# A change to a kernel

A Trainium2 kernel in raw Bass for eight cores. Each change is traced through the code before it is run; then its result is given, and at the end why.

## The inputs

From the reference program:

~~~python
D_MODEL = 1024
BATCH = 8
SEQ = 4096
DEPTH = 1
HEAD_DIM = 64
DIL_PAIRS = ((128, 1), (512, 4), (2048, 16))
DIL_HEADS_PER_GROUP = 4
DIL_HEADS = DIL_HEADS_PER_GROUP * len(DIL_PAIRS)
DIL_WIDTH = DIL_HEADS * HEAD_DIM
DIL_OUT = DIL_HEADS_PER_GROUP * HEAD_DIM
DIL_QBLOCK = 64
NA_HEADS = 8
NA_WIDTH = NA_HEADS * HEAD_DIM
GRID_W = 64
NA_KH_MAX = 8
NA_KW = 16
NA_QC = 16
NA_KC = NA_QC + NA_KW
N_EXPERTS = 16
EC_CAPACITY_FACTOR = 2
EXPERT_FF = 1024
ROPE_THETA = 10000.0
EPS = 1e-6
SPLIT_SIZES = (DIL_WIDTH, DIL_WIDTH, DIL_WIDTH, NA_WIDTH, NA_WIDTH, NA_WIDTH, D_MODEL, D_MODEL)
IN_COLS = sum(SPLIT_SIZES)
SPLIT_POINTS = tuple(sum(SPLIT_SIZES[:i + 1]) for i in range(len(SPLIT_SIZES) - 1))
def setup_inputs(seed: int = 0) -> dict:
    key = jax.random.key(seed)
    ks = jax.random.split(key, 16)
    f32 = jnp.float32
    def nrm(k, shape, scale):
        return jax.random.normal(k, shape, f32) * scale
    def gain(k, shape):
        return 1.0 + 0.05 * jax.random.normal(k, shape, f32)
    L = DEPTH
    return {
        'x': nrm(ks[0], (BATCH, SEQ, D_MODEL), 1.0),
        'norm1_g': gain(ks[1], (L, D_MODEL)),
        'w_in': nrm(ks[2], (L, D_MODEL, IN_COLS), D_MODEL ** -0.5),
        'dil_q_norm_g': gain(ks[3], (L, HEAD_DIM)),
        'dil_k_norm_g': gain(ks[4], (L, HEAD_DIM)),
        'na_q_norm_g': gain(ks[5], (L, HEAD_DIM)),
        'na_k_norm_g': gain(ks[6], (L, HEAD_DIM)),
        'na_rpb': nrm(ks[7], (L, NA_HEADS, 2 * NA_KH_MAX - 1, 2 * NA_KW - 1), 0.1),
        'w_dil_branch': nrm(ks[8], (L, DIL_OUT, D_MODEL), DIL_OUT ** -0.5),
        'w_na_branch': nrm(ks[9], (L, NA_WIDTH, D_MODEL), NA_WIDTH ** -0.5),
        'w_out': nrm(ks[10], (L, D_MODEL, D_MODEL), D_MODEL ** -0.5),
        'norm2_g': gain(ks[11], (L, D_MODEL)),
        'w_router': nrm(ks[12], (L, D_MODEL, N_EXPERTS), D_MODEL ** -0.5),
        'w_gate': nrm(ks[13], (L, N_EXPERTS, D_MODEL, EXPERT_FF), D_MODEL ** -0.5),
        'w_up': nrm(ks[14], (L, N_EXPERTS, D_MODEL, EXPERT_FF), D_MODEL ** -0.5),
        'w_down': nrm(ks[15], (L, N_EXPERTS, EXPERT_FF, D_MODEL), EXPERT_FF ** -0.5),
    }
~~~

## The kernel

This version passes the check below. Parts that the changes do not touch are left out, as marked.

~~~python
import itertools
import numpy as np
from contextlib import ExitStack
import concourse.bass as bass
import concourse.mybir as mybir
from concourse.bass_utils import run_bass_kernel_spmd
F32 = mybir.dt.float32
BF16 = mybir.dt.bfloat16
I32 = mybir.dt.int32
U32 = mybir.dt.uint32
AF = mybir.ActivationFunctionType
ALU = mybir.AluOpType
AX = mybir.AxisListType
S = 4096
D = 1024
NT = 32
EPS = 1e-6
NE = 16
CAP = 512
N_BISECT = 28
NA_ROW0 = [0] + [8 * i - 3 for i in range(1, 8)]
NA_NROW = [12] + [15] * 6 + [11]
NA_COL0 = [0, 9, 25, 41]
NA_NCOL = [24, 31, 31, 23]
NA_VAR = [0] + [1] * 6 + [2]
NA_VOFF = {}
# ... lines 27 to 31 left out
NA_ECOLS = _o
C_IDENT, C_BONES, C_RMAT, C_ONES, C_TRIU = 0, 128, 256, 384, 512
C_DMASK = 640
C_IOTA = C_DMASK + 512
C_RESET = C_IOTA + 512
C_TOK = C_RESET + 512
C_B8 = C_TOK + 64
C_SUM4 = C_B8 + 128
C_TOTAL = C_SUM4 + 16
def host_consts():
    c = np.zeros((128, C_TOTAL), np.float32)
    p = np.arange(128)
    c[:, C_IDENT:C_IDENT + 128] = np.eye(128)
    c[:, C_BONES:C_BONES + 128] = ((p[:, None] // 64) == (p[None, :] // 64)) / 64.0
    R = np.zeros((128, 128), np.float32)
    for i in range(128):
        if i % 64 < 32:
            R[i + 32, i] = -1.0
        else:
            R[i - 32, i] = 1.0
    c[:, C_RMAT:C_RMAT + 128] = R
    c[:, C_ONES:C_ONES + 128] = 1.0
    c[:, C_TRIU:C_TRIU + 128] = (p[:, None] < p[None, :])
    pk = p[:, None]
    q2 = np.arange(512)[None, :] % 256
    c[:, C_DMASK:C_DMASK + 512] = (((q2 >= pk) & (q2 - pk <= 128)) - 1.0) * 30000.0
    c[:, C_IOTA:C_IOTA + 512] = np.arange(512)[None, :]
    rs = np.ones(512, np.float32)
    rs[0::32] = 0.0
    c[:, C_RESET:C_RESET + 512] = rs[None, :]
    tok = np.arange(32)[None, :] * 128 + p[:, None]
    c[:, C_TOK:C_TOK + 32] = tok // 64
    c[:, C_TOK + 32:C_TOK + 64] = tok % 64
    c[:, C_B8:C_B8 + 128] = (p[:, None] // 8) == (p[None, :] // 8)
    c[:, C_SUM4:C_SUM4 + 16] = (p[:, None] % 32) == np.arange(16)[None, :]
    inv = (10000.0 ** (-np.arange(32, dtype=np.float32) / 32)).astype(np.float32)
    pos = np.arange(S, dtype=np.float32)
    ang = (pos[:, None] * inv[None, :]).astype(np.float32)
    cos = np.cos(ang).astype(np.float32).T
    sin = np.sin(ang).astype(np.float32).T
    cosT = np.tile(cos, (4, 1))
    sinT = np.tile(sin, (4, 1))
    negm = np.zeros((128, NA_ECOLS), np.float32)
    dri = np.zeros((128, NA_ECOLS), np.int64)
    dci = np.zeros((128, NA_ECOLS), np.int64)
    for m in range(4):
        for v, i in enumerate((0, 1, 7)):
            nr, ncol = NA_NROW[i], NA_NCOL[m]
            o = NA_VOFF[(v, m)]
            kr = (8 * i + p // 16)[:, None]
            kc = (16 * m + p % 16)[:, None]
            q = np.arange(nr * ncol)
            r = (NA_ROW0[i] + q // ncol)[None, :]
            qc = (NA_COL0[m] + q % ncol)[None, :]
            rs_ = np.clip(r - 4, 0, 56)
            ws = np.clip(qc - 8, 0, 48)
            valid = (kr >= rs_) & (kr < rs_ + 8) & (kc >= ws) & (kc < ws + 16)
            negm[:, o:o + nr * ncol] = (valid - 1.0) * 3750.0
            dri[:, o:o + nr * ncol] = np.clip(kr - r + 7, 0, 14)
            dci[:, o:o + nr * ncol] = np.clip(kc - qc + 15, 0, 30)
    return c, np.ascontiguousarray(cosT), np.ascontiguousarray(sinT), negm, dri, dci
W_SEGS = [('va', 1536, 768), ('qa', 0, 768), ('ka', 768, 768), ('qn', 2304, 512), ('kn', 2816, 512),
          ('vn', 3328, 512), ('ga', 3840, 1024), ('gn', 4864, 1024)]
QK_ROW = {'qa': 0, 'ka': 768, 'qn': 1536, 'kn': 2048}
V_COL = {'va': 0, 'vn': 768}
SG_ROW = {'ga': 0, 'gn': 1024}
GV_COL = {'qa': 0, 'ka': 1, 'qn': 2, 'kn': 3}
CW = 256
PRE = [1, 2, 3, 4, 6, 7, 9, 10, 12, 14]
def build_program():
    nc = bass.Bass("TRN2", target_bir_lowering=False)
    def din(name, shape, dt=F32):
        return nc.dram_tensor(name, list(shape), dt, kind="ExternalInput").ap()
    def dscr(name, shape, dt):
        return nc.dram_tensor(name, list(shape), dt, kind="Internal").ap()
# ... lines 107 to 123 left out
    out_d = nc.dram_tensor("out", [S, D], F32, kind="ExternalOutput").ap()
# ... lines 125 to 130 left out
    def sbuf(es, name, shape, dtype):
        uid[0] += 1
        return es.enter_context(nc.sbuf_tensor("sb%d_%s" % (uid[0], name), list(shape), dtype))
    def psum(es, name, shape, dtype):
        uid[0] += 1
        return es.enter_context(nc.psum_tensor("ps%d_%s" % (uid[0], name), list(shape), dtype))
    def sring(es, name, n, shape, dtype):
        return [sbuf(es, "%s%d" % (name, i), shape, dtype) for i in range(n)]
    def pring(es, name, n, shape, dtype):
        return [psum(es, "%s%d" % (name, i), shape, dtype) for i in range(n)]
    with ExitStack() as es:
        def sem(name):
            return es.enter_context(nc.semaphore(name))
        def sems(name, n):
            return [sem("%s%d" % (name, i)) for i in range(n)]
        cst = sbuf(es, "cst", [128, C_TOTAL], F32)
# ... lines 147 to 155 left out
        ident_f = cst[:, C_IDENT:C_IDENT + 128]
# ... lines 157 to 162 left out
        GD = [1, 4, 16]
        def expert_piece(x, j):
            src = (wg_d, wu_d, wg_d, wu_d, wd_d, wd_d)[j]
            hf = (0, 0, 1, 1, 0, 1)[j]
            return src[x].rearrange("(c p) f -> p c f", p=128)[:, 4 * hf:4 * hf + 4, :]
        def convert(e, k):
            n, m, c = k // 24, k % 24 // 8, k % 8
            e.dma_start(out=wcv_d[n, m, :, c, :], in_=(wg_d, wu_d, wd_d)[m][PRE[n], c * 128:(c + 1) * 128, :]).then_inc(cv_st, 16)
        N_CONV = 24 * len(PRE)
        conv_at = iter(range(N_CONV))
        def convert_next(e, n):
            for k in itertools.islice(conv_at, n):
                convert(e, k)
        NSTG, NVST = 8, 8
# ... lines 177 to 247 left out
        NB = len(itemsB)
# ... lines 249 to 278 left out
        def v_slot(n, j):
            return nvs[n] if j % 4 == 3 else nvs[n] + 1
        def v_stage(n, j):
            return vst[v_slot(n, j) % NVST][:, j % 4, :]
        def v_free(e, n, j):
            k = v_slot(n, j)
            if k > NVST:
                e.wait_ge(vst_st[k % NVST], 16 * ((k - 1) // NVST))
        def stage(n, tb):
            return stg[npair[n] % NSTG][:, (tb % 2) * 512:(tb % 2) * 512 + 512]
        def stg_free(e, n, tb):
            if tb % 2 == 0 and nst[n] > 1:
                e.wait_ge(stg_st[npair[n] % NSTG], 16 * (nst[n] - 1))
        def psA_free(e, n):
            _, ci, kd, a, b = itemsB[n]
            if kd == 'v' and a % 2 == 0:
                e.wait_ge(b_vact, nv_act[n])
            elif kd == 'v':
                e.wait_ge(b_vdve, nv_dve[n])
            elif kd == 'g':
                e.wait_ge(b_sig, ng[n])
            else:
                e.wait_ge(b_nrm, nq[n])
        def load_wchunk(e, ci):
            nm, col0, off = chunks[ci]
            if ci >= 4:
                e.wait_ge(b_mm, chunk_end[ci - 4])
            e.dma_start(out=wbf[ci % 4][:],
                        in_=win_d[:, col0:col0 + CW].rearrange("(c p) n -> p c n", p=128)).then_inc(w_ld[ci % 4], 16)
        def load_x(e, t):
            if t >= 6:
                e.wait_ge(a_xn, t - 5)
            e.dma_start(out=xt[t % 6][:], in_=x_d[t * 128:(t + 1) * 128, :]).then_inc(a_xld[t % 6], 16)
# ... lines 312 to 325 left out
        def B_v_act(e, n, j):
            e.wait_ge(b_mm, n + 1)
            if j % 4 == 0:
                v_free(e, n, j)
            e.copy(out=v_stage(n, j), in_=psA[n % 3][:, 0:CW]).then_inc(b_vact, 1)
        def B_v_dve(e, n, j):
            e.wait_ge(b_mm, n + 1)
            if j % 4 == 1:
                v_free(e, n, j)
            e.tensor_copy(out=v_stage(n, j), in_=psA[n % 3][:, 0:CW]).then_inc(b_vdve, 1)
        def B_v_sp(e, n, j):
            nm, col0, off = chunks[itemsB[n][1]]
            vc = V_COL[nm] + off
            e.wait_ge(b_vact, nv_act[n])
            e.wait_ge(b_vdve, nv_dve[n])
            e.dma_start(out=v_d[(j - 3) * 128:(j + 1) * 128, vc:vc + CW].rearrange("(a p) c -> p a c", p=128),
                        in_=vst[nvs[n] % NVST][:]).then_inc(vst_st[nvs[n] % NVST], 16)
# ... lines 343 to 359 left out
        def va_items(s):
            return range(3 * (s - 4), 3 * (s - 4) + 3) if s >= 4 else ()
# ... lines 362 to 378 left out
        def AB_act(e):
            for t in range(3):
                A_norm_act(e, t)
            for s in range(NT + 4):
                if s + 3 < NT:
                    A_norm_act(e, s + 3)
                for n in va_items(s):
                    j = itemsB[n][3]
                    if j % 2 == 0:
                        B_v_act(e, n, j)
# ... lines 389 to 402 left out
        def AB_pool(e):
            for ci in range(4):
                load_wchunk(e, ci)
            for t in range(NT):
                k = t % 3
                e.wait_ge(a_rr, t + 1)
                if t >= 3:
                    e.wait_ge(a_tr, t - 2)
                e.tensor_scalar(out=xn[k][:], in0=xt[t % 6][:], scalar1=rr[t % 6][:, 0:1], scalar2=1.0,
                                op0=ALU.mult, op1=ALU.mult).then_inc(a_xn, 1)
            load_wchunk(e, 4)
            load_wchunk(e, 5)
# ... lines 415 to 564 left out
        def B_store(e, n, dst, r0, tb):
            k = npair[n] % NSTG
            e.dma_start(out=dst[r0:r0 + 128, (tb - 1) * 512:(tb + 1) * 512], in_=stg[k][:]).then_inc(stg_st[k], 16)
        def B_done(e):
            for k in range(NSTG):
                e.wait_ge(stg_st[k], 16 * c_st[k])
            for k in range(NVST):
                e.wait_ge(vst_st[k], 16 * ((c_vs + NVST - 1 - (k - 1) % NVST) // NVST))
# ... lines 573 to 602 left out
        NC_ = len(itemsC)
        end_c = {pi: max(n for n in range(NC_) if itemsC[n][0] == pi) + 1 for pi in range(6)}
        NWIN = 8 * 6
        def c_cols(n):
            pi, r, jj = itemsC[n]
            L = S // GD[pairs[pi][0]]
            return (64 if jj == 0 else 0), (448 if jj == L // 256 - 1 else 512)
        def c_pieces(n):
            pi, r, jj = itemsC[n]
            L = S // GD[pairs[pi][0]]
# ... lines 613 to 628 left out
        def C_load_V(e, g):
            d = GD[g]
            nblk = S // d // 128
            for r in range(d):
                e.dma_start(out=Vg[g % 2][:, r * nblk:(r + 1) * nblk, :],
                            in_=v_d[:, g * 256:(g + 1) * 256].rearrange("(j p r) c -> r p j c", p=128, r=d)[r]).then_inc(vg_ld[g % 2], 16)
        def C_load_pair(e, pi):
            g, hp = pairs[pi]
            k_ = pi % 2
            row = (4 * g + 2 * hp) * 64
            if pi >= 2:
                e.wait_ge(c_s, end_c[pi - 2])
            e.dma_start(out=qD[k_][:], in_=qkT_d[row:row + 128, :]).then_inc(qd_ld[k_], 16)
            e.dma_start(out=kD[k_][:], in_=qkT_d[768 + row:768 + row + 128, :]).then_inc(qd_ld[k_], 16)
        def C_sp(e):
            B_done(e)
            C_load_pair(e, 0)
            C_load_V(e, 0)
            C_load_pair(e, 1)
            C_load_V(e, 1)
            C_load_pair(e, 2)
            C_load_pair(e, 3)
            e.wait_ge(c_win, 16)
            C_load_V(e, 2)
            C_load_pair(e, 4)
            C_load_pair(e, 5)
        def C_pe(e):
            B_done(e)
            e.wait_ge(cstb_rdy, 2)
            for i in range(NC_ + 1):
                if i < NC_:
# ... lines 660 to 663 left out
                    L = S // d
# ... lines 665 to 707 left out
        def c_tokens(buf, win):
            g, w = pairs[win // 8][0], win % 8
            d = GD[g]
            if g == 0:
                return buf[:, w * 512:(w + 1) * 512]
            if g == 1:
                return buf.rearrange("p (u r) -> p r u", r=d)[:, w // 2, (w % 2) * 512:(w % 2) * 512 + 512]
            return buf.rearrange("p (u r) -> p r u", r=d)[:, 2 * w:2 * w + 2, :]
        def c_like(ap, win):
            return ap.rearrange("p (r u) -> p r u", r=2) if pairs[win // 8][0] == 2 else ap
# ... lines 718 to 768 left out
        def C_pool(e):
            for w in range(40):
                e.wait_ge(c_win, w + 4)
                convert_next(e, 1)
        def C_done(e):
            e.wait_ge(c_yT, 16)
        esDE = ExitStack()
        attnT = sbuf(esDE, "attnT", [128, 4, S], BF16)
        PA = sbuf(esDE, "PA", [128, 2, D], BF16)
        PB = sbuf(esDE, "PB", [128, 4, D], BF16)
# ... lines 779 to 806 left out
        NGD = 4 * 32
        NBLK = 4 * 9
        def na_low(i):
            return (0, 4, 0) if i == 0 else (0, 7, 1)
        def na_high(i):
            return (4, 8, 0) if i == 0 else ((7, 8, 0) if i < 7 else (7, 4, 0))
        def D_load_pair(e, hp):
            k_ = hp % 2
            if hp >= 2:
                e.wait_ge(d_s, 32 * (hp - 1))
            e.dma_start(out=q2[k_][:], in_=qkT_d[1536 + hp * 128:1536 + hp * 128 + 128, :]).then_inc(q2_ld[k_], 16)
            e.dma_start(out=k2[k_][:], in_=qkT_d[2048 + hp * 128:2048 + hp * 128 + 128, :]).then_inc(q2_ld[k_], 16)
        def D_sp(e):
            C_done(e)
            for hp in range(4):
                D_load_pair(e, hp)
        def D_load_bias(e, h):
            if h >= 4:
                e.wait_ge(d_s, 32 * (h // 2 - 1))
            e.dma_start(out=Eh[h % 4][:], in_=nabias_d[h]).then_inc(nb_ld[h % 4], 16)
# ... lines 827 to 899 left out
        def D_act(e):
# ... lines 901 to 906 left out
            for G in range(NGD + 3):
# ... lines 908 to 913 left out
                if n >= 0 and n % 4 == 0 and (n % 32) // 4 >= 1:
                    B = (n // 32) * 9 + (n % 32) // 4
# ... lines 916 to 945 left out
        WO = sbuf(esE, "WO", [128, 8, D], BF16)
# ... lines 947 to 992 left out
        NU = 4 * NT + 32
        def tile_at(u, off):
            t = (u - off) // 4
            return t if (u - off) % 4 == 0 and 0 <= t < NT else None
        def half_at(u, off):
            q = u - off
            return q if 0 <= q < 128 else None
# ... lines 1000 to 1017 left out
        def E_pool(e):
# ... lines 1019 to 1021 left out
            for u in range(NU):
                q = half_at(u, 2)
                if q is not None:
# ... lines 1025 to 1029 left out
                    e.tensor_tensor(out=mT[tb % 2][:, ob, hf * 256:(hf + 1) * 256], in0=m1[q % 2][:], in1=m2[q % 2][:],
                                    op=ALU.add).then_inc(e_mT, 1)
        def E_dve(e):
            e.wait_ge(d_att, NBLK)
            e.wait_ge(wr_ld, 32)
            for u in range(NU):
                t = tile_at(u, 24)
                if t is not None:
# ... lines 1038 to 1044 left out
                    e.scalar_tensor_tensor(out=h2f[t % 2][:], in0=x1[t % 2][:], scalar=rr2[k_][:, 0:1], in1=g2r[:],
                                           op0=ALU.mult, op1=ALU.mult).then_inc(e_h2f, 1)
                t = tile_at(u, 21)
                if t is not None:
# ... lines 1049 to 1053 left out
                    for ch in range(2):
                        csl = slice(ch * 512, (ch + 1) * 512)
                        e.wait_ge(e_px, 2 * t + ch + 1)
                        e.tensor_tensor(out=x1[t % 2][:, csl], in0=psX[ch][:], in1=xt2[t % 2][:, csl], op=ALU.add).then_inc(e_x1, 1)
                q = half_at(u, 1)
                if q is not None:
# ... lines 1060 to 1064 left out
                    if q >= 2:
                        e.wait_ge(e_mT, q - 1)
                    e.tensor_tensor(out=m1[q % 2][:], in0=psE[q % 2][:, 0:256], in1=sg[tb % 2][:, ob, hsl], op=ALU.mult).then_inc(e_m, 1)
                    e.tensor_tensor(out=m2[q % 2][:], in0=psE[q % 2][:, 256:512], in1=sg[tb % 2][:, 8 + ob, hsl], op=ALU.mult).then_inc(e_m, 1)
            e.wait_ge(e_lg, NT)
            e.tensor_copy(out=lg_all[:].rearrange("p t e -> p (t e)"), in_=lgp[:]).then_inc(e_lgc, 1)
        def E_pe(e):
# ... lines 1072 to 1074 left out
            for u in range(NU):
                t = tile_at(u, 32)
                if t is not None:
                    e.wait_ge(e_lS, t + 1)
                    e.matmul(lgp[:, t * NE:(t + 1) * NE], lhsT=lS[t % 2][:], rhs=cst[:, C_SUM4:C_SUM4 + 16],
                             start=True, stop=True).then_inc(e_lg, 1)
                t = tile_at(u, 30)
                if t is not None:
# ... lines 1083 to 1101 left out
                if t is not None:
# ... lines 1103 to 1106 left out
                    for ch in range(2):
                        if t >= 1:
                            e.wait_ge(e_x1, 2 * t - 1 + ch)
                        for c in range(8):
                            ins = e.matmul(psX[ch][:], lhsT=mT[tb % 2][:, c, a * 128:(a + 1) * 128],
# ... lines 1112 to 1127 left out
        def E_act(e):
            e.wait_ge(d_att, NBLK)
            def load_gates(tb):
                if tb >= 2:
                    e.wait_ge(e_m, 32 * (tb - 1))
                e.dma_start(out=sg[tb % 2][:],
                            in_=sgT_d[:, tb * 512:(tb + 1) * 512].rearrange("(o p) t -> p o t", p=128)).then_inc(sg_ld[tb % 2], 16)
            load_gates(0)
            load_gates(1)
            for u in range(NU):
# ... lines 1138 to 1157 left out
                if t is not None:
                    k_ = t % 3
                    e.wait_ge(e_x1, 2 * t + 2)
                    if t >= 1:
                        e.wait_ge(e_rs, t)
                    e.activation(out=junk2[:], in_=x1[t % 2][:], func=AF.Square, accum_out=ss2[k_][:]).then_inc(e_ss, 1)
                    e.wait_ge(e_ss, t + 1)
                    if t >= 3:
                        e.wait_ge(e_rr, t - 2)
                    e.activation(out=rs2[k_][:], in_=ss2[k_][:], func=AF.Sqrt, scale=1.0 / D, bias=EPS).then_inc(e_rs, 1)
                if u % 16 == 2 and 2 <= (u - 2) // 16 + 1 < 8:
                    load_gates((u - 2) // 16 + 1)
        def E_done(e):
            e.wait_ge(e_lgc, 1)
            for k in range(2):
                e.wait_ge(out_st[k], 16 * 16)
                e.wait_ge(h2_st[k], 16 * 16)
# ... lines 1175 to 1186 left out
        esF = ExitStack()
        mx = sbuf(esF, "mx", [128, NT], F32)
        sh = sbuf(esF, "sh", [128, NT, NE], F32)
        sm = sbuf(esF, "sm", [128, NT], F32)
        affT = sbuf(esF, "affT", [128, NE, NT], F32)
        affS = sbuf(esF, "affS", [128, 512], F32)
        ge = sbuf(esF, "ge", [128, 512], BF16)
        lo = sbuf(esF, "lo", [128, 1], F32)
        mid = sbuf(esF, "mid", [128, 1], F32)
        got = sbuf(esF, "got", [128, 1], F32)
        cntp = sbuf(esF, "cntp", [128, 1], F32)
        sel = sbuf(esF, "sel", [128, 512], F32)
        csum = sbuf(esF, "csum", [128, 512], F32)
        slot = sbuf(esF, "slot", [128, 512], F32)
        ltb = sbuf(esF, "ltb", [128, 512], F32)
        slotm = sbuf(esF, "slotm", [128, 512], F32)
        r1 = sbuf(esF, "r1", [128, 512], F32)
# ... lines 1204 to 1213 left out
        cpsb = psum(esG, "cpsb", [128, 512], F32)
        esG.close()
        totp, ppp, ccp, tpa = psG[0], psG[1], psG[2], psG[3]
        f_v = sem("f_v")
        f_exp = sem("f_exp")
        f_cnt = sem("f_cnt")
        f_tot = sem("f_tot")
        f_sel = sem("f_sel")
        f_pp = sem("f_pp")
        f_aff = sem("f_aff")
        f_ts = sem("f_ts")
        f_lo = sem("f_lo")
        f_pool = sem("f_pool")
        def F_dve(e):
            nv = [0]
            def step(ins):
                nv[0] += 1
                ins.then_inc(f_v, 1)
                e.wait_ge(f_v, nv[0])
            E_done(e)
            step(e.tensor_reduce(out=mx[:], in_=lg_all[:], axis=AX.X, op=ALU.max))
            step(e.tensor_tensor(out=sh[:], in0=lg_all[:], in1=mx[:, :, None].to_broadcast([128, NT, NE]), op=ALU.subtract))
            e.wait_ge(f_exp, 1)
            step(e.tensor_reduce(out=sm[:], in_=sh[:], axis=AX.X, op=ALU.add))
            step(e.reciprocal(out=sm[:], in_=sm[:]))
            e.tensor_tensor(out=affT[:].rearrange("p e i -> p i e"), in0=sh[:],
                            in1=sm[:, :, None].to_broadcast([128, NT, NE]), op=ALU.mult).then_inc(f_aff, 1)
            step(e.memset(lo[:], 0.0))
            step(e.memset(mid[:], 0.5))
            e.wait_ge(f_ts, 1)
            step(e.tensor_copy(out=affS[:], in_=tpa[:]))
            for itb in range(N_BISECT):
                e.tensor_scalar(out=ge[:], in0=affS[:], scalar1=mid[:, 0:1], scalar2=0.0, op0=ALU.is_ge, op1=ALU.add,
                                accum_out=cntp[:]).then_inc(f_cnt, 1)
                e.wait_ge(f_tot, itb + 1)
                step(e.scalar_tensor_tensor(out=got[:], in0=totp[:, 0:1], scalar=float(CAP), in1=mid[:], op0=ALU.is_ge, op1=ALU.mult))
                step(e.tensor_scalar(out=mid[:], in0=got[:], scalar1=lo[:, 0:1], scalar2=0.5 ** (itb + 2), op0=ALU.max, op1=ALU.add))
                e.tensor_tensor(out=lo[:], in0=lo[:], in1=got[:], op=ALU.max).then_inc(f_lo, 1)
                e.wait_ge(f_lo, itb + 1)
            e.wait_ge(f_ts, 2)
            e.tensor_tensor(out=sel[:].rearrange("p (e i) -> p e i", i=NT), in0=affT[:],
                            in1=tpa[:, 0:128].rearrange("p (e s) -> p e s", s=8)[:, :, 0:1].to_broadcast([128, NE, NT]),
                            op=ALU.is_ge).then_inc(f_sel, 1)
            e.wait_ge(f_pp, 1)
            step(e.tensor_tensor_scan(out=csum[:], data0=cst[:, C_RESET:C_RESET + 512], data1=ccp[:],
                                      initial=0.0, op0=ALU.mult, op1=ALU.add))
            step(e.tensor_tensor(out=slot[:], in0=csum[:], in1=ccp[:], op=ALU.subtract))
            e.wait_ge(f_pp, 2)
            step(e.tensor_tensor(out=slot[:], in0=slot[:], in1=ppp[:], op=ALU.add))
            step(e.scalar_tensor_tensor(out=ltb[:], in0=slot[:], scalar=float(CAP), in1=sel[:], op0=ALU.is_lt, op1=ALU.mult))
            step(e.scalar_tensor_tensor(out=slotm[:], in0=slot[:], scalar=1.0, in1=ltb[:], op0=ALU.add, op1=ALU.mult))
            step(e.tensor_scalar(out=sli[:], in0=slotm[:], scalar1=-1.0, scalar2=None, op0=ALU.add))
            step(e.tensor_scalar(out=shi[:], in0=sli[:], scalar1=2, scalar2=None, op0=ALU.arith_shift_right))
            step(e.tensor_copy(out=shb[:], in_=shi[:]))
            step(e.tensor_scalar(out=shi[:], in0=sli[:], scalar1=3, scalar2=None, op0=ALU.bitwise_and))
            step(e.tensor_copy(out=slb[:], in_=shi[:]))
            e.wait_ge(f_pool, 8)
        def F_act(e):
            e.wait_ge(f_v, 2)
            e.activation(out=sh[:], in_=sh[:], func=AF.Exp).then_inc(f_exp, 1)
        def F_pool(e):
            e.tensor_copy(out=iob[:], in_=cst[:, C_IOTA:C_IOTA + 128]).then_inc(f_pool, 1)
            e.tensor_copy(out=vals[:, :, :, 0], in_=cst[:, C_TOK:C_TOK + 32][:, None, :].to_broadcast([128, NE, NT])).then_inc(f_pool, 1)
            e.tensor_copy(out=vals[:, :, :, 1], in_=cst[:, C_TOK + 32:C_TOK + 64][:, None, :].to_broadcast([128, NE, NT])).then_inc(f_pool, 1)
            r1v = r1[:].rearrange("p (e i) -> p e i", i=NT)
            e.wait_ge(f_aff, 1)
            e.tensor_copy(out=vals[:, :, :, 2], in_=affT[:]).then_inc(f_pool, 1)
            e.wait_ge(f_pool, 4)
            e.tensor_tensor(out=r1v, in0=affT[:], in1=vals[:, :, :, 2], op=ALU.subtract).then_inc(f_pool, 1)
            e.wait_ge(f_pool, 5)
            e.tensor_copy(out=vals[:, :, :, 3], in_=r1v).then_inc(f_pool, 1)
            e.wait_ge(f_pool, 6)
            e.tensor_tensor(out=r1v, in0=r1v, in1=vals[:, :, :, 3], op=ALU.subtract).then_inc(f_pool, 1)
            e.wait_ge(f_pool, 7)
            e.tensor_copy(out=vals[:, :, :, 4], in_=r1v).then_inc(f_pool, 1)
        def F_pe(e):
            E_done(e)
            e.wait_ge(f_aff, 1)
            for q in range(4):
                ins = e.transpose(tpa[:, q * 128:(q + 1) * 128], affT[:].rearrange("p e (s q) -> p q (e s)", q=4)[:, q], ident_f)
            ins.then_inc(f_ts, 1)
            for itb in range(N_BISECT):
                e.wait_ge(f_cnt, itb + 1)
                e.matmul(totp[:, 0:1], lhsT=cst[:, C_B8:C_B8 + 128], rhs=cntp[:], start=True, stop=True).then_inc(f_tot, 1)
            e.wait_ge(f_lo, N_BISECT)
            e.transpose(tpa[:, 0:128], lo[:, 0:1].to_broadcast([128, 128]), ident_f).then_inc(f_ts, 1)
            e.wait_ge(f_sel, 1)
            e.matmul(ccp[:], lhsT=ones_f, rhs=sel[:], start=True, stop=True).then_inc(f_pp, 1)
            e.matmul(ppp[:], lhsT=triu_f, rhs=sel[:], start=True, stop=True).then_inc(f_pp, 1)
        wg_ld = sems("wg_ld", 4)
        wc_ld = sems("wc_ld", 2)
        xg_ld = sems("xg_ld", 2)
# ... lines 1306 to 1320 left out
        g_dn = sem("g_dn")
        g_y = sem("g_y")
        def G_compact_dve(e, x):
            k_ = x % 2
            esl = slice(x * NT, (x + 1) * NT)
            if x >= 1:
                e.wait_ge(g_cp, x)
            e.tensor_tensor(out=He[:], in0=iob[:, None, :].to_broadcast([128, NT, 128]),
                            in1=shb[:, esl, None].to_broadcast([128, NT, 128]), op=ALU.is_equal)
            e.tensor_tensor(out=Le[:], in0=iob[:, None, 0:4].to_broadcast([128, NT, 4]),
                            in1=slb[:, esl, None].to_broadcast([128, NT, 4]), op=ALU.is_equal).then_inc(g_le, 1)
            e.wait_ge(g_le, x + 1)
            e.tensor_tensor(out=LVe[:], in0=Le[:, :, :, None].to_broadcast([128, NT, 4, 5]),
                            in1=vals[:, x, :, None, :].to_broadcast([128, NT, 4, 5]), op=ALU.mult).then_inc(g_he, 1)
        def G_index_dve(e, x):
            k_ = x % 2
            c3 = csb[k_][:].rearrange("p (a b) -> p a b", b=5)
            e.wait_ge(g_cs, x + 1)
            e.scalar_tensor_tensor(out=idf[k_][:], in0=c3[:, :, 0], scalar=64.0, in1=c3[:, :, 1],
                                   op0=ALU.mult, op1=ALU.add).then_inc(g_id, 1)
            e.wait_ge(g_id, 2 * x + 1)
            e.tensor_copy(out=idx_all[:, x, :], in_=idf[k_][:]).then_inc(g_idx, 1)
            e.wait_ge(g_idx, x + 1)
            e.tensor_tensor(out=idf[k_][:], in0=c3[:, :, 2], in1=c3[:, :, 3], op=ALU.add).then_inc(g_id, 1)
            e.wait_ge(g_id, 2 * x + 2)
            e.tensor_tensor(out=gate_all[:, x, :], in0=c3[:, :, 4], in1=idf[k_][:], op=ALU.add).then_inc(g_gt, 1)
        def G_compact_pe(e, x):
            e.wait_ge(g_he, x + 1)
            if x >= 1:
                e.wait_ge(g_cs, x)
            for i in range(NT):
                ins = e.matmul(cpsb[:, 0:20], lhsT=He[:, i, :], rhs=LVe[:, i].rearrange("p a b -> p (a b)"),
                               start=(i == 0), stop=(i == NT - 1))
            ins.then_inc(g_cp, 1)
        def G_compact_act(e, x):
            e.wait_ge(g_cp, x + 1)
            if x >= 2:
                e.wait_ge(g_gt, x - 1)
            e.copy(out=csb[x % 2][:], in_=cpsb[:, 0:20]).then_inc(g_cs, 1)
        def G_load(e, x, j):
            k_ = x % 2
            m, hf = (0, 1, 0, 1, 2, 2)[j], (0, 0, 1, 1, 0, 1)[j]
            if x >= 2:
                if j < 4:
                    e.wait_ge(g_pu, 8 * (x - 1))
                else:
                    e.wait_ge(g_dn, 8 * (x - 1))
            buf = wdn[k_] if j >= 4 else wgu[2 * k_ + j % 2]
            dst = buf[:, 4 * hf:4 * hf + 4, :]
            if x in PRE:
                e.dma_start(out=dst, in_=wcv_d[PRE.index(x), m, :, 4 * hf:4 * hf + 4, :]).then_inc(wg_ld[2 * k_ + j // 4], 16)
            else:
                e.dma_start(out=dst, in_=expert_piece(x, j)).then_inc(wc_ld[j // 4], 16)
        def G_loaded(e, x, dn):
            n_ = 32 if dn else 64
            if x in PRE:
                e.wait_ge(wg_ld[2 * (x % 2) + dn], n_ * len([y for y in PRE if y <= x and y % 2 == x % 2]))
            else:
                e.wait_ge(wc_ld[dn], n_ * len([y for y in range(x + 1) if y not in PRE]))
        def G_gather(e, x):
            e.wait_ge(g_idx, x + 1)
            for sc in range(4):
                s_ = (4 * x + sc) % 8
                if x >= 2:
                    e.wait_ge(g_tr, 4 * (x - 2) + sc + 1)
                e.indirect_dma_start(out=xg[s_][:], out_offset=None, in_=h2_d,
                                     in_offset=bass.IndirectOffsetOnAxis(ap=idx_all[:, x, sc:sc + 1], axis=0)).then_inc(xg_ld[x % 2], 16)
        def G_scatter(e, x):
            e.wait_ge(g_y, 8 * (x + 1))
            if x >= 1:
                for sc in range(4):
                    e.wait_ge(sc_st[sc], 16 * x)
            for sc in range(4):
                e.indirect_dma_start(out=out_d, out_offset=bass.IndirectOffsetOnAxis(ap=idx_all[:, x, sc:sc + 1], axis=0),
                                     in_=yst[sc][:], in_offset=None, compute_op=ALU.add).then_inc(sc_st[sc], 16)
        def G_pool(e):
            E_done(e)
            for x in range(2):
                for j in range(6):
                    if x not in PRE:
                        G_load(e, x, j)
            F_pool(e)
            G_gather(e, 0)
            G_gather(e, 1)
            for x in range(NE):
                if x + 2 < NE:
                    G_gather(e, x + 2)
                    for j in range(6):
                        if x + 2 not in PRE:
                            G_load(e, x + 2, j)
                G_scatter(e, x)
        def G_tr_pe(e, x):
            for sc in range(4):
                s_ = (4 * x + sc) % 8
                i = 4 * x + sc
                if sc == 0:
                    e.wait_ge(xg_ld[x % 2], 64 * (x // 2 + 1))
                if i >= 2:
                    if i % 2 == 0:
                        e.wait_ge(g_xa, i // 2)
                    else:
                        e.wait_ge(g_xd, i // 2)
                for c in range(8):
                    ins = e.transpose(tpG[sc % 2][:, c, :], xg[s_][:, c * 128:(c + 1) * 128], ident_b)
                ins.then_inc(g_tr, 1)
        def bank_free(e, i):
            x, j = i // 24, i % 24
            if j >= 16:
                e.wait_ge(g_y, 8 * x + j - 15)
            elif j % 2 == 0:
                e.wait_ge(g_sa, 8 * x + j // 2 + 1)
            else:
                e.wait_ge(g_at, 8 * x + j // 2 + 1)
        def G_pe(e):
            G_compact_pe(e, 0)
            G_tr_pe(e, 0)
            G_compact_pe(e, 1)
            for x in range(NE):
                xT = xinT[x % 2]
                aT = actT[x % 2]
                k_ = x % 2
                if x + 2 < NE:
                    G_compact_pe(e, x + 2)
                e.wait_ge(g_xa, 2 * (x + 1))
                e.wait_ge(g_xd, 2 * (x + 1))
                G_loaded(e, x, 0)
                for fh in range(2):
                    for fc in range(4):
                        i = 24 * x + 8 * fh + 2 * fc
                        fsl = slice((4 * fh + fc) * 128, (4 * fh + fc + 1) * 128)
                        pa, pu = psG[i % 5], psG[(i + 1) % 5]
                        if i >= 5:
                            bank_free(e, i - 5)
                        for c in range(8):
                            ins = e.matmul(pa[:], lhsT=wgu[2 * k_][:, c, fsl], rhs=xT[:, c, :],
                                           start=(c == 0), stop=(c == 7))
                        ins.then_inc(g_pa, 1)
                        if i + 1 >= 5:
                            bank_free(e, i - 4)
                        for c in range(8):
                            ins = e.matmul(pu[:], lhsT=wgu[2 * k_ + 1][:, c, fsl], rhs=xT[:, c, :],
                                           start=(c == 0), stop=(c == 7))
                        ins.then_inc(g_pu, 1)
                if x + 1 < NE:
                    G_tr_pe(e, x + 1)
                e.wait_ge(g_at, 8 * (x + 1))
                G_loaded(e, x, 1)
                for ch in range(2):
                    for sc in range(4):
                        i = 24 * x + 16 + 4 * ch + sc
                        bank_free(e, i - 5)
                        for fc in range(8):
                            ins = e.matmul(psG[i % 5][:], lhsT=aT[:, fc, sc * 128:(sc + 1) * 128], rhs=wdn[k_][:, fc, ch * 512:(ch + 1) * 512],
                                           start=(fc == 0), stop=(fc == 7))
                        ins.then_inc(g_dn, 1)
        def G_act(e):
            def tr_copies(x):
                if x >= 2:
                    e.wait_ge(g_pu, 8 * (x - 1))
                for sc in (0, 2):
                    e.wait_ge(g_tr, 4 * x + sc + 1)
                    e.copy(out=xinT[x % 2][:, :, sc * 128:(sc + 1) * 128], in_=tpG[0][:]).then_inc(g_xa, 1)
            G_compact_act(e, 0)
            tr_copies(0)
            G_compact_act(e, 1)
            for x in range(NE):
                if x + 2 < NE:
                    G_compact_act(e, x + 2)
                for fh in range(2):
                    for fc in range(4):
                        q = 8 * x + 4 * fh + fc
                        i = 24 * x + 8 * fh + 2 * fc
                        e.wait_ge(g_pa, q + 1)
                        if q >= 3:
                            e.wait_ge(g_at, q - 2)
                        e.activation(out=sa[q % 3][:], in_=psG[i % 5][:], func=AF.Silu).then_inc(g_sa, 1)
                if x + 1 < NE:
                    tr_copies(x + 1)
                for ch in range(2):
                    for sc in range(4):
                        i = 24 * x + 16 + 4 * ch + sc
                        e.wait_ge(g_dn, 8 * x + 4 * ch + sc + 1)
                        if ch == 0:
                            if sc == 0:
                                e.wait_ge(g_gt, x + 1)
                            if x >= 1:
                                e.wait_ge(sc_st[sc], 16 * x)
                        e.activation(out=yst[sc][:, ch * 512:(ch + 1) * 512], in_=psG[i % 5][:], func=AF.Copy,
                                     scale=gate_all[:, x, sc:sc + 1]).then_inc(g_y, 1)
        def G_dve(e):
            def tr_copies(x):
                if x >= 2:
                    e.wait_ge(g_pu, 8 * (x - 1))
                for sc in (1, 3):
                    e.wait_ge(g_tr, 4 * x + sc + 1)
                    e.tensor_copy(out=xinT[x % 2][:, :, sc * 128:(sc + 1) * 128], in_=tpG[1][:]).then_inc(g_xd, 1)
            G_compact_dve(e, 0)
            G_index_dve(e, 0)
            G_compact_dve(e, 1)
            tr_copies(0)
            G_index_dve(e, 1)
            for x in range(NE):
                if x + 2 < NE:
                    G_compact_dve(e, x + 2)
                    G_index_dve(e, x + 2)
                if x >= 2:
                    e.wait_ge(g_dn, 8 * (x - 1))
                for fh in range(2):
                    for fc in range(4):
                        q = 8 * x + 4 * fh + fc
                        i = 24 * x + 8 * fh + 2 * fc + 1
                        e.wait_ge(g_pu, q + 1)
                        e.wait_ge(g_sa, q + 1)
                        e.tensor_tensor(out=actT[x % 2][:, 4 * fh + fc, :], in0=sa[q % 3][:], in1=psG[i % 5][:],
                                        op=ALU.mult).then_inc(g_at, 1)
                if x + 1 < NE:
                    tr_copies(x + 1)
        def G_sp(e):
            E_done(e)
            e.wait_ge(cv_st, 16 * N_CONV)
            for x in PRE:
                for j in range(6):
                    G_load(e, x, j)
            for sc in range(4):
                e.wait_ge(sc_st[sc], 16 * NE)
        with nc.Block() as block:
            @block.tensor
            def _(e):
                AB_pe(e)
                B_pe(e)
                C_pe(e)
                D_pe(e)
                E_pe(e)
                F_pe(e)
                G_pe(e)
            @block.scalar
            def _(e):
                AB_act(e)
                B_act(e)
                C_act(e)
                D_act(e)
                E_act(e)
                F_act(e)
                G_act(e)
            @block.vector
            def _(e):
                AB_dve(e)
                B_dve(e)
                C_dve(e)
                D_dve(e)
                E_dve(e)
                F_dve(e)
                G_dve(e)
            @block.gpsimd
            def _(e):
                AB_pool(e)
                B_pool(e)
                C_pool(e)
                D_pool(e)
                E_pool(e)
                G_pool(e)
            @block.sync
            def _(e):
                AB_sp(e)
                B_sp(e)
                C_sp(e)
                D_sp(e)
                E_sp(e)
                G_sp(e)
    return nc
_CACHE = {}
def kernel(x, norm1_g, w_in, dil_q_norm_g, dil_k_norm_g, na_q_norm_g, na_k_norm_g, na_rpb,
# ... lines 1593 to 1597 left out
    gv = f(np.stack([np.tile(np.asarray(g)[0], 2) for g in (dil_q_norm_g, dil_k_norm_g, na_q_norm_g, na_k_norm_g)], axis=1))
# ... lines 1599 to 1615 left out
~~~

## The check

Each version is built for the chip and then run in the instruction-level simulator with its race detector on. The run must end, and the outputs must be finite and agree with the reference within bounds. A version can fail by a data race, a semaphore race, a deadlock, NaN or inf, wrong values, a read of memory that it has not written, or a refusal by the build. The simulator fills memory that was never written with NaN and refuses most reads of bytes that still belong to an earlier tile.

## Change 1, to the kernel above

~~~diff
--- before.py
+++ after.py
@@ -17,7 +17,7 @@
 EPS = 1e-6
 NE = 16
 CAP = 512
-N_BISECT = 28
+N_ROUND = 14
 NA_ROW0 = [0] + [8 * i - 3 for i in range(1, 8)]
 NA_NROW = [12] + [15] * 6 + [11]
 NA_COL0 = [0, 9, 25, 41]
@@ -37,7 +37,8 @@
 C_TOK = C_RESET + 512
 C_B8 = C_TOK + 64
 C_SUM4 = C_B8 + 128
-C_TOTAL = C_SUM4 + 16
+C_B8N = C_SUM4 + 16
+C_TOTAL = C_B8N + 128
 def host_consts():
     c = np.zeros((128, C_TOTAL), np.float32)
     p = np.arange(128)
@@ -63,6 +64,7 @@
     c[:, C_TOK:C_TOK + 32] = tok // 64
     c[:, C_TOK + 32:C_TOK + 64] = tok % 64
     c[:, C_B8:C_B8 + 128] = (p[:, None] // 8) == (p[None, :] // 8)
+    c[:, C_B8N:C_B8N + 128] = -0.5 * c[:, C_B8:C_B8 + 128]
     c[:, C_SUM4:C_SUM4 + 16] = (p[:, None] % 32) == np.arange(16)[None, :]
     inv = (10000.0 ** (-np.arange(32, dtype=np.float32) / 32)).astype(np.float32)
     pos = np.arange(S, dtype=np.float32)
@@ -1191,10 +1193,11 @@
         affT = sbuf(esF, "affT", [128, NE, NT], F32)
         affS = sbuf(esF, "affS", [128, 512], F32)
         ge = sbuf(esF, "ge", [128, 512], BF16)
-        lo = sbuf(esF, "lo", [128, 1], F32)
-        mid = sbuf(esF, "mid", [128, 1], F32)
-        got = sbuf(esF, "got", [128, 1], F32)
-        cntp = sbuf(esF, "cntp", [128, 1], F32)
+        gea = sbuf(esF, "gea", [128, 512], BF16)
+        mid = sbuf(esF, "mid", [128, 3], F32)
+        got = sring(esF, "got", 2, [128, 4], F32)
+        cntp = sbuf(esF, "cntp", [128, 2], F32)
+        cnta = sbuf(esF, "cnta", [128, 1], F32)
         sel = sbuf(esF, "sel", [128, 512], F32)
         csum = sbuf(esF, "csum", [128, 512], F32)
         slot = sbuf(esF, "slot", [128, 512], F32)
@@ -1217,11 +1220,14 @@
         f_v = sem("f_v")
         f_exp = sem("f_exp")
         f_cnt = sem("f_cnt")
+        f_cnta = sem("f_cnta")
+        f_mid = sem("f_mid")
         f_tot = sem("f_tot")
         f_sel = sem("f_sel")
         f_pp = sem("f_pp")
         f_aff = sem("f_aff")
         f_ts = sem("f_ts")
+        f_as = sem("f_as")
         f_lo = sem("f_lo")
         f_pool = sem("f_pool")
         def F_dve(e):
@@ -1238,18 +1244,27 @@
             step(e.reciprocal(out=sm[:], in_=sm[:]))
             e.tensor_tensor(out=affT[:].rearrange("p e i -> p i e"), in0=sh[:],
                             in1=sm[:, :, None].to_broadcast([128, NT, NE]), op=ALU.mult).then_inc(f_aff, 1)
-            step(e.memset(lo[:], 0.0))
-            step(e.memset(mid[:], 0.5))
+            base = cst[:, C_IOTA + 1:C_IOTA + 4]
+            step(e.memset(got[0][:], 0.0))
+            e.tensor_scalar(out=mid[:], in0=base, scalar1=0.25, scalar2=None, op0=ALU.mult).then_inc(f_mid, 1)
+            e.wait_ge(f_mid, 1)
             e.wait_ge(f_ts, 1)
-            step(e.tensor_copy(out=affS[:], in_=tpa[:]))
-            for itb in range(N_BISECT):
-                e.tensor_scalar(out=ge[:], in0=affS[:], scalar1=mid[:, 0:1], scalar2=0.0, op0=ALU.is_ge, op1=ALU.add,
-                                accum_out=cntp[:]).then_inc(f_cnt, 1)
-                e.wait_ge(f_tot, itb + 1)
-                step(e.scalar_tensor_tensor(out=got[:], in0=totp[:, 0:1], scalar=float(CAP), in1=mid[:], op0=ALU.is_ge, op1=ALU.mult))
-                step(e.tensor_scalar(out=mid[:], in0=got[:], scalar1=lo[:, 0:1], scalar2=0.5 ** (itb + 2), op0=ALU.max, op1=ALU.add))
-                e.tensor_tensor(out=lo[:], in0=lo[:], in1=got[:], op=ALU.max).then_inc(f_lo, 1)
-                e.wait_ge(f_lo, itb + 1)
+            e.tensor_copy(out=affS[:], in_=tpa[:]).then_inc(f_as, 1)
+            e.wait_ge(f_as, 1)
+            for r in range(N_ROUND):
+                g0, g1_ = got[r % 2], got[(r + 1) % 2]
+                for k in range(2):
+                    ins = e.tensor_scalar(out=ge[:], in0=affS[:], scalar1=mid[:, k:k + 1], scalar2=0.0, op0=ALU.is_ge, op1=ALU.add,
+                                          accum_out=cntp[:, k:k + 1])
+                ins.then_inc(f_cnt, 1)
+                e.wait_ge(f_tot, r + 1)
+                step(e.scalar_tensor_tensor(out=g0[:, 0:3], in0=totp[:, 0:3], scalar=float(CAP), in1=mid[:], op0=ALU.is_ge, op1=ALU.mult))
+                e.tensor_reduce(out=g1_[:, 3:4], in_=g0[:], axis=AX.X, op=ALU.max).then_inc(f_lo, 1)
+                e.wait_ge(f_lo, r + 1)
+                if r + 1 < N_ROUND:
+                    e.scalar_tensor_tensor(out=mid[:], in0=base, scalar=0.25 ** (r + 2), in1=g1_[:, 3:4].to_broadcast([128, 3]),
+                                           op0=ALU.mult, op1=ALU.add).then_inc(f_mid, 1)
+                    e.wait_ge(f_mid, r + 2)
             e.wait_ge(f_ts, 2)
             e.tensor_tensor(out=sel[:].rearrange("p (e i) -> p e i", i=NT), in0=affT[:],
                             in1=tpa[:, 0:128].rearrange("p (e s) -> p e s", s=8)[:, :, 0:1].to_broadcast([128, NE, NT]),
@@ -1271,6 +1286,12 @@
         def F_act(e):
             e.wait_ge(f_v, 2)
             e.activation(out=sh[:], in_=sh[:], func=AF.Exp).then_inc(f_exp, 1)
+            e.wait_ge(f_as, 1)
+            for r in range(N_ROUND):
+                e.wait_ge(f_mid, r + 1)
+                if r:
+                    e.wait_ge(f_tot, r)
+                e.activation(out=gea[:], in_=affS[:], func=AF.Sign, scale=-1.0, bias=mid[:, 2:3], accum_out=cnta[:]).then_inc(f_cnta, 1)
         def F_pool(e):
             e.tensor_copy(out=iob[:], in_=cst[:, C_IOTA:C_IOTA + 128]).then_inc(f_pool, 1)
             e.tensor_copy(out=vals[:, :, :, 0], in_=cst[:, C_TOK:C_TOK + 32][:, None, :].to_broadcast([128, NE, NT])).then_inc(f_pool, 1)
@@ -1292,11 +1313,16 @@
             for q in range(4):
                 ins = e.transpose(tpa[:, q * 128:(q + 1) * 128], affT[:].rearrange("p e (s q) -> p q (e s)", q=4)[:, q], ident_f)
             ins.then_inc(f_ts, 1)
-            for itb in range(N_BISECT):
-                e.wait_ge(f_cnt, itb + 1)
-                e.matmul(totp[:, 0:1], lhsT=cst[:, C_B8:C_B8 + 128], rhs=cntp[:], start=True, stop=True).then_inc(f_tot, 1)
-            e.wait_ge(f_lo, N_BISECT)
-            e.transpose(tpa[:, 0:128], lo[:, 0:1].to_broadcast([128, 128]), ident_f).then_inc(f_ts, 1)
+            for r in range(N_ROUND):
+                if r:
+                    e.wait_ge(f_lo, r)
+                e.matmul(totp[:, 2:3], lhsT=cst[:, C_B8:C_B8 + 128], rhs=cst[:, C_IOTA + 256:C_IOTA + 257], start=True, stop=False)
+                e.wait_ge(f_cnta, r + 1)
+                e.matmul(totp[:, 2:3], lhsT=cst[:, C_B8N:C_B8N + 128], rhs=cnta[:], start=False, stop=True)
+                e.wait_ge(f_cnt, r + 1)
+                e.matmul(totp[:, 0:2], lhsT=cst[:, C_B8:C_B8 + 128], rhs=cntp[:], start=True, stop=True).then_inc(f_tot, 1)
+            e.wait_ge(f_lo, N_ROUND)
+            e.transpose(tpa[:, 0:128], got[N_ROUND % 2][:, 3:4].to_broadcast([128, 128]), ident_f).then_inc(f_ts, 1)
             e.wait_ge(f_sel, 1)
             e.matmul(ccp[:], lhsT=ones_f, rhs=sel[:], start=True, stop=True).then_inc(f_pp, 1)
             e.matmul(ppp[:], lhsT=triu_f, rhs=sel[:], start=True, stop=True).then_inc(f_pp, 1)
@@ -1386,11 +1412,11 @@
                 e.indirect_dma_start(out=xg[s_][:], out_offset=None, in_=h2_d,
                                      in_offset=bass.IndirectOffsetOnAxis(ap=idx_all[:, x, sc:sc + 1], axis=0)).then_inc(xg_ld[x % 2], 16)
         def G_scatter(e, x):
-            e.wait_ge(g_y, 8 * (x + 1))
             if x >= 1:
                 for sc in range(4):
                     e.wait_ge(sc_st[sc], 16 * x)
             for sc in range(4):
+                e.wait_ge(g_y, 8 * x + 2 * sc + 2)
                 e.indirect_dma_start(out=out_d, out_offset=bass.IndirectOffsetOnAxis(ap=idx_all[:, x, sc:sc + 1], axis=0),
                                      in_=yst[sc][:], in_offset=None, compute_op=ALU.add).then_inc(sc_st[sc], 16)
         def G_pool(e):
@@ -1405,10 +1431,13 @@
             for x in range(NE):
                 if x + 2 < NE:
                     G_gather(e, x + 2)
-                    for j in range(6):
+                    for j in range(4):
                         if x + 2 not in PRE:
                             G_load(e, x + 2, j)
                 G_scatter(e, x)
+                if x + 2 < NE and x + 2 not in PRE:
+                    for j in range(4, 6):
+                        G_load(e, x + 2, j)
         def G_tr_pe(e, x):
             for sc in range(4):
                 s_ = (4 * x + sc) % 8
@@ -1433,14 +1462,12 @@
                 e.wait_ge(g_at, 8 * x + j // 2 + 1)
         def G_pe(e):
             G_compact_pe(e, 0)
+            G_compact_pe(e, 1)
             G_tr_pe(e, 0)
-            G_compact_pe(e, 1)
             for x in range(NE):
                 xT = xinT[x % 2]
                 aT = actT[x % 2]
                 k_ = x % 2
-                if x + 2 < NE:
-                    G_compact_pe(e, x + 2)
                 e.wait_ge(g_xa, 2 * (x + 1))
                 e.wait_ge(g_xd, 2 * (x + 1))
                 G_loaded(e, x, 0)
@@ -1461,13 +1488,15 @@
                             ins = e.matmul(pu[:], lhsT=wgu[2 * k_ + 1][:, c, fsl], rhs=xT[:, c, :],
                                            start=(c == 0), stop=(c == 7))
                         ins.then_inc(g_pu, 1)
+                    if fh == 0 and x + 2 < NE:
+                        G_compact_pe(e, x + 2)
                 if x + 1 < NE:
                     G_tr_pe(e, x + 1)
                 e.wait_ge(g_at, 8 * (x + 1))
                 G_loaded(e, x, 1)
-                for ch in range(2):
-                    for sc in range(4):
-                        i = 24 * x + 16 + 4 * ch + sc
+                for sc in range(4):
+                    for ch in range(2):
+                        i = 24 * x + 16 + 2 * sc + ch
                         bank_free(e, i - 5)
                         for fc in range(8):
                             ins = e.matmul(psG[i % 5][:], lhsT=aT[:, fc, sc * 128:(sc + 1) * 128], rhs=wdn[k_][:, fc, ch * 512:(ch + 1) * 512],
@@ -1481,12 +1510,12 @@
                     e.wait_ge(g_tr, 4 * x + sc + 1)
                     e.copy(out=xinT[x % 2][:, :, sc * 128:(sc + 1) * 128], in_=tpG[0][:]).then_inc(g_xa, 1)
             G_compact_act(e, 0)
+            G_compact_act(e, 1)
             tr_copies(0)
-            G_compact_act(e, 1)
             for x in range(NE):
-                if x + 2 < NE:
-                    G_compact_act(e, x + 2)
                 for fh in range(2):
+                    if fh == 1 and x + 2 < NE:
+                        G_compact_act(e, x + 2)
                     for fc in range(4):
                         q = 8 * x + 4 * fh + fc
                         i = 24 * x + 8 * fh + 2 * fc
@@ -1496,10 +1525,10 @@
                         e.activation(out=sa[q % 3][:], in_=psG[i % 5][:], func=AF.Silu).then_inc(g_sa, 1)
                 if x + 1 < NE:
                     tr_copies(x + 1)
-                for ch in range(2):
-                    for sc in range(4):
-                        i = 24 * x + 16 + 4 * ch + sc
-                        e.wait_ge(g_dn, 8 * x + 4 * ch + sc + 1)
+                for sc in range(4):
+                    for ch in range(2):
+                        i = 24 * x + 16 + 2 * sc + ch
+                        e.wait_ge(g_dn, 8 * x + 2 * sc + ch + 1)
                         if ch == 0:
                             if sc == 0:
                                 e.wait_ge(g_gt, x + 1)
@@ -1517,15 +1546,17 @@
             G_compact_dve(e, 0)
             G_index_dve(e, 0)
             G_compact_dve(e, 1)
+            G_index_dve(e, 1)
+            G_compact_dve(e, 2)
             tr_copies(0)
-            G_index_dve(e, 1)
             for x in range(NE):
-                if x + 2 < NE:
+                if x >= 1 and x + 2 < NE:
                     G_compact_dve(e, x + 2)
-                    G_index_dve(e, x + 2)
                 if x >= 2:
                     e.wait_ge(g_dn, 8 * (x - 1))
                 for fh in range(2):
+                    if fh == 1 and x + 2 < NE:
+                        G_index_dve(e, x + 2)
                     for fc in range(4):
                         q = 8 * x + 4 * fh + fc
                         i = 24 * x + 8 * fh + 2 * fc + 1
~~~

### Trace

1. The hunks in order, without judgement.
- `N_BISECT = 28` becomes `N_ROUND = 14`. The constant table gains `C_B8N`, 128 columns of -0.5 times the 8-block matrix.
- `lo`, `mid[128,1]`, `got` and `cntp[128,1]` become `gea`, `mid[128,3]`, `got` ring of 2 by [128,4], `cntp[128,2]` and `cnta`.
- Semaphores `f_cnta`, `f_mid`, `f_as` are added.
- F_dve, F_act and F_pe become a four-way search: DVE counts two thresholds, ACT the third, PE sums into `totp[:, 0:3]`.
- G_scatter waits per `sc`. G_pool moves loads j=4,5 behind the scatter.
- G_pe, G_act and G_dve move the compactions, and the down projection becomes `sc`-major.

2. Search arithmetic. `C_IOTA + 1:C_IOTA + 4` holds 1, 2, 3, so round 0 tests 0.25, 0.5, 0.75. `got[0]` is zeroed, so column 3 carries a low bound of 0. Round r writes `g0[:, 0:3]` and reduces all four columns into `g1_[:, 3:4]`.
- r=0: got[0] to got[1] column 3.
- r=1: `got[1][:, 0:3]` is written before the four-column read, and the result goes to got[0] column 3.
- r=13: the result lands in got[0], and the transpose reads `got[N_ROUND % 2]`, which is got[0].

Steps are 0.25^(r+2), the last (r=12) being 2^-28, the old resolution. No column is read unwritten.

3. Does the ACT count equal the DVE count? `func=AF.Sign, scale=-1.0, bias=mid[:, 2:3]` sums (#below - #above) over 512 elements per partition. The first matmul gives 8 * 256 = 2048, and the second subtracts half the block's sign sum. With 4096 values that is #above plus half of the ties. An exact tie counts 0.5, so the third threshold can be refused where `is_ge` would accept it. The search then settles on a bound just below the tied value, which `is_ge` in `sel` still includes. An extra value in so thin a gap would be a rarity, and `slot < CAP` caps the number anyway. All numbers are halves below 4096, exact in fp32. The values hold.

4. PSUM group. Column 2 uses `start=True, stop=False` then `start=False, stop=True`; afterwards `totp[:, 0:2]` starts in the same bank. Could the later start destroy column 2? The Trainium skill's PSUM page says a first matmul clears has_written bits of the bank and not data; column 2's group is already finished, so its value remains. The order within PE is program order, as the TensorE page states for matmuls. `f_tot` sits on the last matmul, so column 2 has landed too.

5. PE against the DVE read of `totp`. The next round's first matmul now goes out before `f_cnt`. It waits `f_lo, r`, incremented by the reduce, which follows a stepped read of `totp`. Round 0 is after `f_aff`, which follows E_done and ACT's Exp, so no earlier E reader of that bank is active.

6. DVE and ACT sharing. ACT waits `f_as` for `affS`, `f_mid, r+1` for `mid`. DVE rewrites `mid` only after `f_tot, r+1`, which PE gives after `f_cnta, r+1`. ACT's `cnta` rewrite waits `f_tot, r`. r=0: f_mid 1; r=7: f_mid 8 and f_tot 7; r=13: f_mid 14, which DVE issues at r=12. The counts agree, with no fifteenth increment expected.

7. Two DVE instructions write `ge` back to back for k=0,1 with no wait between. Is that a race? Neither reads `ge`, and nobody else does. The VectorE page says that the next op, if held, does not start until the pipe empties; its warning is about read-after-write, and none exists here. The accumulators go to separate columns, and `f_cnt` on the second instruction follows both, as FIFO order gives. How the detector treats such a pair of writes is the one residue; the contents are unused.

8. Operand legality. `totp[:, 0:3]` is the only PSUM input of its instruction; `mid` is in SBUF. The broadcast of `g1_[:, 3:4]` is a free-dimension step of 0. The bias is a [128,1] pointer. `cnta` is fp32. Space growth is about 1.6 KiB and the total cannot be formed.

9. Down projection. Item `i = 24x + 16 + 2*sc + ch` is done when `g_dn` reaches 8x + 2sc + ch + 1, which ACT waits. bank_free gives 8x + j - 15 = 8x + 2sc + ch + 1 for `g_y`, the same number. Scatter waits 8x + 2sc + 2: x=0, sc=0 gives 2, both halves of `yst[0]`; sc=3 gives 8; x=15, sc=3 gives 128. ACT's rewrite of `yst[sc]` still waits `sc_st[sc]`. This matches.

10. Compaction prologue. DVE runs compact 0, index 0, compact 1 (g_cp 1), index 1 (g_cs 2), compact 2 (g_cp 2). PE runs compact 0, compact 1 (g_he 2, g_cs 1), then transposes. ACT copies 0 and 1, then tr_copies. Nothing there needs the transposes first, so no circle.

11. Loop, x=0. PE issues four pairs, then compact 2 needs g_he 3 (prologue) and g_cs 2. ACT, after four Silu, waits g_cp 3 and g_gt 1. DVE, after four multiplies, waits g_cs 3. PE's first-half bank waits ask only for first-half ACT and DVE work. Middle, x=6: compact 8 on DVE waits g_cp 8, given in iteration 5; index 8 follows g_cs 9. Last, x=13: compact 15; x=14 and 15 skip. `He` and `LVe` are rewritten only after `g_cp`, `cpsb` after `g_cs`, `csb` after `g_gt`.

12. Pool. Iteration x: gather x+2 waits g_idx x+3, available half way through expert x, whose weights came in iteration x-2, before the loop for x=0, or from SP. Loads j<4 wait g_pu 8(x+1); scatter follows down x; loads j=4,5 wait g_dn 8(x+1), due by then. For x+2=5, 8, 11, 13, 15 the `wdn` load precedes expert x+2's down wait. `wc_ld[0]` and `[1]` count separately, so moving j=4,5 changes no sum. No engine waits on Pool's later work in order to release Pool's earlier wait.

13. Partly hidden bodies such as E_pe and B_pe are untouched and not guessed at. Nothing found fails. The riskiest new access is ACT and DVE sharing `mid` and `affS` with PE's early start in `totp`, closed by `e.wait_ge(f_tot, r + 1)` and `e.wait_ge(f_lo, r)`. The repeated `ge` write leaves some doubt. The forecast is that the version passes.

Verdict before the run: it passes the check (chance of passing: 76 in 100).

### Result

The version failed with a data race.

~~~text
RaceCondition: Single-core race (core 0)
WRITE(sb201_ge) without proper synchronization with prior op WRITE(sb201_ge) which is DVE instruction #1141, but this WRITE is only synchronized with DVE instructions through #1140.
Prior Instruction I-24942 : DVE TensorScalarPtr out=[dt.bfloat16@sb201_ge_set:[[512, 128], [1, 512]], dt.float32@sb206_cntp_set:[[2, 128], [1, 1]]] in=[dt.float32@sb200_affS_set:[[512, 128], [1, 512]], dt.float32@sb203_mid_set:[[3, 128], [1, 1]], 0] op0=AluOpType.is_ge reverse0=False op1=AluOpType.add reverse1=False apply_transpose=False is_tensor_scalar_addr=False is_scalar_tensor_tensor=False is_tensor_tensor_scan=False negate_second_output=False 
Current Instruction I-24943 : DVE TensorScalarPtr out=[dt.bfloat16@sb201_ge_set:[[512, 128], [1, 512]], dt.float32@sb206_cntp_set+1:[[2, 128], [1, 1]]] in=[dt.float32@sb200_affS_set:[[512, 128], [1, 512]], dt.float32@sb203_mid_set+1:[[3, 128], [1, 1]], 0] op0=AluOpType.is_ge reverse0=False op1=AluOpType.add reverse1=False apply_transpose=False is_tensor_scalar_addr=False is_scalar_tensor_tensor=False is_tensor_tensor_scan=False negate_second_output=False  update:S[f_cnt]++1
~~~

## Trying a fix

The message names two DVE writes of `ge`. I-24942, which is DVE #1141, compares with `mid` column 0 and puts its sum in `cntp` column 0. I-24943 uses `mid+1` and `cntp+1` and carries the `f_cnt` update. The added `for k in range(2)` issues both with the whole of `ge[:]` as output. Only the second gets an increment and no wait stands between them, so the second is ordered only through #1140. Step 7 excused this pair by queue order and unused contents, but a write after a write also needs completion. The repair makes k=1 wait for k=0. `step` supplies an increment of `f_v` and its wait; a second `ge` buffer would also do but takes space. The other printed pair, `He` and `Le`, writes different tensors.

~~~diff
--- before.py
+++ after.py
@@ -1257,4 +1257,6 @@
                     ins = e.tensor_scalar(out=ge[:], in0=affS[:], scalar1=mid[:, k:k + 1], scalar2=0.0, op0=ALU.is_ge, op1=ALU.add,
                                           accum_out=cntp[:, k:k + 1])
+                    if k == 0:
+                        step(ins)
                 ins.then_inc(f_cnt, 1)
                 e.wait_ge(f_tot, r + 1)
~~~

The wait after k=0 orders both `ge` and `cntp` writes. The next round's k=0 follows `f_tot`, which PE gives after `f_cnt`, so that repeat is ordered too. `step` counts its own increments, and ACT's only `f_v` wait, for 2, is answered before `f_exp`; 14 more increments disturb nothing. No space is added. What remains is a second fault hidden so far, in PE's early start in `totp` or the moved expert work; the recounted semaphores there agree. Chance of passing: 86 in 100.

The patched version passed the check.

The run confirms that the wait removes the report and that the moved expert work passes beside it; the patched version was not run on a chip. The patch cures the fault: k=1 now starts after k=0 has completed. It gives up the back-to-back issue of the two counts in each of 14 rounds. `The other printed pair` is too narrow: `m1` and `m2` in `E_dve` are another, also with separate outputs.

## Why change 1 failed

The rule that decides the case comes from the message: place in the DVE queue does not order two writes to the same bytes; the later one needs a wait or an explicit drain that covers the earlier one's completion. Before the change each round wrote `ge` once, and `e.wait_ge(f_tot, itb + 1)`, which PE answers after `f_cnt`, stood before the next write.

On a chip the contents of `ge` are read by nobody, so that overwrite could do no damage. The first count's completion rested on DVE queue order alone, which the PSUM page calls strict FIFO. Likely only the checker objects (not run).

The trace in hindsight. Step 7 went wrong. It found the pair, "Two DVE instructions write `ge` back to back for k=0,1 with no wait between", then closed it with the VectorE pipeline flush and "none exists here", assuming that only read-after-write needs a semaphore. The VectorE page calls that flush a start-to-start gap and not a data-visibility fence. The printed code showed the practice: the old `F_dve` passes nearly every dependent DVE instruction through `step`, which waits on its own increment. The unread output did not matter, because the check reports two unordered writes to the same memory whether or not anything reads them.

Step 3 treats ties as rare; its half-count for an exact tie is right. Step 2's column 3 and step 9's counts recount correctly. The patched version keeps the rest of that search unchanged.

To carry over. When a change makes two raw Bass DVE instructions write scratch outputs, even unread ones, check that the outputs share no bytes or that a semaphore wait or an explicit drain covering the first write's completion lies between the two.
